# Reordering of operand splits at the start of the output projection, and of one probability-split stage in the forgetting-attention pair loop

A Trainium2 kernel in raw Bass, reviewed for correctness before it was run.

## The reference

~~~python
import math
import jax, jax.numpy as jnp
from jax import lax
import numpy as np
D_MODEL = 2048
BATCH = 1
SEQ = 512
DEPTH = 1
CHUNK = 64
MEM_LEN = 256
H_A = 16
HKV_A = 2
G_A = H_A // HKV_A
HD_A = 64
WINDOW = 128
W_CH = WINDOW // CHUNK
H_B = 16
HD_B = 64
QBLK = 128
H_C = 4
HD_C = 256
NUM_BUCKETS = 32
MAX_DISTANCE = 128
A_Q = H_A * HD_A
A_KV = HKV_A * HD_A
B_W = H_B * HD_B
C_W = H_C * HD_C
N_BRANCH = 3
BRANCH_W = 1024
LN_EPS = 1e-5
SPLIT_SIZES = (A_Q, A_KV, A_KV, A_Q,
               B_W, B_W, B_W, H_B, B_W,
               C_W, C_W,
               N_BRANCH * D_MODEL)
N_IN = sum(SPLIT_SIZES)
kernel_name = "hybrid_swa_sink_fox_memxattn_deepnorm"
def layer_norm(x, g, b):
    xf = x.astype(jnp.float32)
    mu = jnp.mean(xf, axis=-1, keepdims=True)
    var = jnp.mean(jnp.square(xf - mu), axis=-1, keepdims=True)
    y = (xf - mu) * lax.rsqrt(var + LN_EPS)
    return (y * g.astype(jnp.float32) + b.astype(jnp.float32)).astype(x.dtype)
def split_columns(t):
    idx = np.cumsum(SPLIT_SIZES)[:-1].tolist()
    return jnp.split(t, idx, axis=-1)
def t5_bucket(rel):
    nb = NUM_BUCKETS // 2
    max_exact = nb // 2
    ret = jnp.where(rel > 0, nb, 0)
    n = jnp.abs(rel)
    n_f = jnp.maximum(n, 1).astype(jnp.float32)
    large = max_exact + (jnp.log(n_f / max_exact) / math.log(MAX_DISTANCE / max_exact)
                         * (nb - max_exact)).astype(jnp.int32)
    large = jnp.minimum(large, nb - 1)
    return ret + jnp.where(n < max_exact, n, large)
def window_rel_bias(rel_table):
    kw = W_CH * CHUNK
    i = jnp.arange(CHUNK)[:, None]
    j = jnp.arange(kw)[None, :]
    rel = j - (W_CH - 1) * CHUNK - i
    return rel_table[t5_bucket(rel)]
def chunk_windows(t):
    bn, s, h, d = t.shape
    nc = s // CHUNK
    tc = t.reshape(bn, nc, CHUNK, h, d)
    parts = [jnp.pad(tc, ((0, 0), (lag, 0), (0, 0), (0, 0), (0, 0)))[:, :nc]
             for lag in range(W_CH - 1, -1, -1)]
    return jnp.concatenate(parts, axis=2)
def swa_sink_attention(q, k, v, sinks, rel_table):
    bn, s = q.shape[0], q.shape[1]
    nc = s // CHUNK
    kw = W_CH * CHUNK
    qc = q.reshape(bn, nc, CHUNK, HKV_A, G_A, HD_A)
    kwin = chunk_windows(k)
    vwin = chunk_windows(v)
    sc = jnp.einsum('bcqhgd,bckhd->bchgqk', qc, kwin).astype(jnp.float32) * (HD_A ** -0.5)
    bias = window_rel_bias(rel_table).astype(jnp.float32)
    bias = bias.transpose(2, 0, 1).reshape(HKV_A, G_A, CHUNK, kw)
    sc = sc + bias
    lag = (W_CH - 1) - jnp.arange(kw) // CHUNK
    valid = (jnp.arange(nc)[:, None] - lag[None, :]) >= 0
    sc = jnp.where(valid[None, :, None, None, None, :], sc, -jnp.inf)
    sink = sinks.astype(jnp.float32).reshape(HKV_A, G_A, 1, 1)
    m = jnp.maximum(jnp.max(sc, axis=-1, keepdims=True), sink)
    p = jnp.exp(sc - m)
    p = p / (jnp.sum(p, axis=-1, keepdims=True) + jnp.exp(sink - m))
    o = jnp.einsum('bchgqk,bckhd->bcqhgd', p.astype(v.dtype), vwin)
    return o.reshape(bn, s, A_Q)
def forgetting_attention(q, k, v, cum_logf):
    bn, s = q.shape[0], q.shape[1]
    key_pos = jnp.arange(s)
    def block(i):
        q0 = i * QBLK
        qb = lax.dynamic_slice_in_dim(q, q0, QBLK, axis=1)
        cq = lax.dynamic_slice_in_dim(cum_logf, q0, QBLK, axis=2)
        sc = jnp.einsum('bqhd,bkhd->bhqk', qb, k).astype(jnp.float32) * (HD_B ** -0.5)
        sc = sc + cq[..., :, None] - cum_logf[:, :, None, :]
        mask = (q0 + jnp.arange(QBLK))[:, None] >= key_pos[None, :]
        sc = jnp.where(mask[None, None], sc, -jnp.inf)
        p = jax.nn.softmax(sc, axis=-1)
        return jnp.einsum('bhqk,bkhd->bqhd', p.astype(v.dtype), v)
    out = lax.map(block, jnp.arange(s // QBLK))
    return out.transpose(1, 0, 2, 3, 4).reshape(bn, s, B_W)
def memory_attention(q, mk, mv):
    bn, s = q.shape[0], q.shape[1]
    sc = jnp.einsum('bqhd,bmhd->bhqm', q, mk).astype(jnp.float32) * (HD_C ** -0.5)
    p = jax.nn.softmax(sc, axis=-1)
    o = jnp.einsum('bhqm,bmhd->bqhd', p.astype(mv.dtype), mk * 0 + mv) if False else jnp.einsum('bhqm,bmhd->bqhd', p.astype(mv.dtype), mv)
    return o.reshape(bn, s, C_W)
def setup_inputs(seed: int = 0) -> dict:
    key = jax.random.key(seed)
    ks = jax.random.split(key, 16)
    beta = (8.0 * DEPTH) ** -0.25
    f32 = jnp.float32
    x = jax.random.normal(ks[0], (BATCH, SEQ, D_MODEL), f32)
    mem = jax.random.normal(ks[1], (BATCH, MEM_LEN, D_MODEL), f32)
    ln_in_g = 1.0 + 0.02 * jax.random.normal(ks[2], (D_MODEL,), f32)
    ln_in_b = 0.02 * jax.random.normal(ks[3], (D_MODEL,), f32)
    rel_table = 0.5 * jax.random.normal(ks[4], (NUM_BUCKETS, H_A), f32)
    col_scale = jnp.concatenate([
        jnp.ones((A_Q + A_KV,), f32), jnp.full((A_KV,), beta, f32), jnp.ones((A_Q + 2 * B_W,), f32),
        jnp.full((B_W,), beta, f32), jnp.ones((H_B + B_W + 2 * C_W + N_BRANCH * D_MODEL,), f32)])
    w_in = jax.random.normal(ks[5], (DEPTH, D_MODEL, N_IN), f32) * (D_MODEL ** -0.5) * col_scale
    b_gate = 0.02 * jax.random.normal(ks[6], (DEPTH, N_BRANCH, D_MODEL), f32)
    b_forget = jnp.linspace(1.0, 6.0, H_B, dtype=f32)[None, :] + 0.1 * jax.random.normal(ks[7], (DEPTH, H_B), f32)
    sinks = 0.5 * jax.random.normal(ks[8], (DEPTH, H_A), f32)
    mkv_scale = jnp.concatenate([jnp.ones((C_W,), f32), jnp.full((C_W,), beta, f32)])
    w_mem_kv = jax.random.normal(ks[9], (DEPTH, D_MODEL, 2 * C_W), f32) * (D_MODEL ** -0.5) * mkv_scale
    w_branch = jax.random.normal(ks[10], (DEPTH, N_BRANCH, BRANCH_W, D_MODEL), f32) * (BRANCH_W ** -0.5) * beta
    w_out = jax.random.normal(ks[11], (DEPTH, D_MODEL, D_MODEL), f32) * (D_MODEL ** -0.5) * beta
    ln_g = 1.0 + 0.02 * jax.random.normal(ks[12], (DEPTH, D_MODEL), f32)
    ln_b = 0.02 * jax.random.normal(ks[13], (DEPTH, D_MODEL), f32)
    return {"x": x, "mem": mem, "ln_in_g": ln_in_g, "ln_in_b": ln_in_b, "rel_table": rel_table,
            "w_in": w_in, "b_gate": b_gate, "b_forget": b_forget, "sinks": sinks,
            "w_mem_kv": w_mem_kv, "w_branch": w_branch, "w_out": w_out, "ln_g": ln_g, "ln_b": ln_b}
def reference(x, mem, ln_in_g, ln_in_b, rel_table, w_in, b_gate, b_forget, sinks,
              w_mem_kv, w_branch, w_out, ln_g, ln_b):
    alpha = (2.0 * DEPTH) ** 0.25
    bn, s = x.shape[0], x.shape[1]
    h = layer_norm(x, ln_in_g, ln_in_b)
    for l in range(DEPTH):
        proj = h @ w_in[l]
        (aq, ak, av, ag, bq, bk, bv, bf, bg, cq, cg, mg) = split_columns(proj)
        oa = swa_sink_attention(aq.reshape(bn, s, H_A, HD_A), ak.reshape(bn, s, HKV_A, HD_A),
                                av.reshape(bn, s, HKV_A, HD_A), sinks[l], rel_table)
        logf = jax.nn.log_sigmoid(bf.astype(jnp.float32) + b_forget[l].astype(jnp.float32))
        cum_logf = jnp.transpose(jnp.cumsum(logf, axis=1), (0, 2, 1))
        ob = forgetting_attention(bq.reshape(bn, s, H_B, HD_B), bk.reshape(bn, s, H_B, HD_B),
                                  bv.reshape(bn, s, H_B, HD_B), cum_logf)
        mkv = mem @ w_mem_kv[l]
        mk, mv = jnp.split(mkv, 2, axis=-1)
        oc = memory_attention(cq.reshape(bn, s, H_C, HD_C), mk.reshape(bn, MEM_LEN, H_C, HD_C),
                              mv.reshape(bn, MEM_LEN, H_C, HD_C))
        branches = (oa * jax.nn.silu(ag), ob * jax.nn.silu(bg), oc * jax.nn.silu(cg))
        merged = None
        for n in range(N_BRANCH):
            gate = jax.nn.sigmoid(mg[..., n * D_MODEL:(n + 1) * D_MODEL] + b_gate[l, n])
            term = gate * (branches[n] @ w_branch[l, n])
            merged = term if merged is None else merged + term
        y = merged @ w_out[l]
        h = layer_norm(alpha * h + y, ln_g[l], ln_b[l])
    return h
_drawn_inputs = setup_inputs
def setup_inputs(seed=0):
    import zlib
    import numpy as np
    out = dict(_drawn_inputs(seed))
    spreads = {}
    factors = {'mem': 8.0,
     'ln_in_g': 2.772,
     'ln_in_b': 2.939,
     'rel_table': 8.0,
     'b_gate': 8.0,
     'b_forget': 147.072,
     'sinks': 200.0,
     'w_mem_kv': 8.0,
     'ln_g': 24.551,
     'ln_b': 23.453}
    for name, (base, spread) in spreads.items():
        noise = np.random.default_rng([zlib.crc32(name.encode()), seed]).standard_normal(out[name].shape)
        drawn = base * np.exp(spread * noise) if base else spread * noise
        out[name] = __import__('jax').numpy.asarray(drawn.astype(out[name].dtype))
    for name, factor in factors.items():
        out[name] = (out[name] * factor).astype(out[name].dtype)
    return out
~~~

## The kernel before

This version passed the check below.

Parts that the change does not touch are left out, as marked.

~~~python
from contextlib import ExitStack
import concourse.bass as bass
from concourse import mybir
F32 = mybir.dt.float32
F32R = mybir.dt.float32r
BF16 = mybir.dt.bfloat16
ALU = mybir.AluOpType
ACT = mybir.ActivationFunctionType
AX = mybir.AxisListType
P = 128
D = 2048
SEQ = 512
MEM = 256
TT = SEQ // P
MT = MEM // P
KT = D // P
BW = 1024
BT = BW // P
HEADS = 16
PAIRS = HEADS // 2
HC = 4
WIN = 192
LN_EPS = 1e-5
ALPHA = 2.0 ** 0.25
NEG = -1e30
TOEP = 320
N_BRANCH = 3
AQ, AK, AV, AG = 0, 1024, 1152, 1280
BQ, BK, BV, BF, BG = 2304, 3328, 4352, 5376, 5392
CQ, CG, MG = 6416, 7440, 8464
RING = 4
LOOKAHEAD = 3
CW = 1024
CK = CW // P
KV_GROUPS = 2
CH_K = 0
CH_F = CH_K + 8 * HC
CH_C = CH_F + 2
CH_B = CH_C + 8 * HC
CH_P = CH_B + 2
CH_AV = CH_P + 4 * PAIRS
CH_A = CH_AV + 2
CH_M = CH_A + 4 * PAIRS
CH_OUT = CH_M + 4 * N_BRANCH * (D // 512)
CH_END = CH_OUT
JOB_K = 0
JOB_F = JOB_K + 4
JOB_C = JOB_F + 1
JOB_B = JOB_C + 4 * HC
JOB_P = JOB_B + 1
JOB_AV = JOB_P + 2 * PAIRS
JOB_A = JOB_AV + 1
JOB_END = JOB_A + 2 * PAIRS
FILL_K = 8
FILL_MK = FILL_K
FILL_H = FILL_MK + 4
FILL_C = FILL_H + KT
FILL_B = FILL_C + 2 * HC
FILL_KV = FILL_B + 8 * PAIRS
FILL_A = FILL_KV + 1
FILL_M = FILL_A + 4 * PAIRS
HALF = SEQ // 2
GROUPS = KV_GROUPS + 6
PRODUCTS = 7
G1, G5, G6, G2, G7, G3, G4 = range(PRODUCTS)
PIECES = PRODUCTS * BT
# ... lines 67 to 70 left out
LN_STEPS, F_STEPS, PRESET_STEPS = 4 * TT, 9, 4
OUT_STEPS = 12 + 4 * TT + 6
OUT_GROUPS = 2
DOUBLES = BT // 2
OUT_RING = 4
OUT_ORDER = (G1, G3, G5, G2, G6, G7, G4)
OUT_SEQ = [[(p, d) for p in OUT_ORDER for d in range(DOUBLES)] for g in range(OUT_GROUPS)]
OUT_SEQ[0][0:2 * DOUBLES] = [(p, d) for p in (G1, G3) for d in range(3)] + [(G1, 3), (G3, 3)]
OUT_POS = [{pd: n for n, pd in enumerate(seq)} for seq in OUT_SEQ]
def double(g, p, d):
    return PRODUCTS * DOUBLES * g + OUT_POS[g][p, d]
OUT_BASE = PIECES * GROUPS
LEFT_ORDER = [(p, d) for d in range(3) for p in (G5, G3)] + [(G1, d) for d in range(4)]
LEFT_ORDER += [(G3, 3), (G5, 3)] + [(p, d) for p in (G2, G6, G7) for d in range(4)]
LEFT_AT = {pd: n for n, pd in enumerate(LEFT_ORDER)}
H_FILLS = {21: (0, 1), 22: (2,), 23: (3, 4), 24: (5,), 25: (6, 7), 26: (8,), 27: (9, 10), 28: (11,),
           29: (12, 13), 30: (14, 15)}
SUMS_AT = {(0, 3): 0, (0, 6): 1, (1, 0): 2, (1, 3): 3, (1, 6): 4, (2, 0): 5, (2, 3): 6, (2, 6): 7}
RESIDUAL_AT = {2: (0, 1), 4: (2,), 5: (3,)}
# ... lines 90 to 103 left out
def program(nc, x, mem, ln_in_g, ln_in_b, rel_table, w_in, b_gate, b_forget, sinks,
# ... lines 105 to 109 left out
    r_dram = nc.dram_tensor("residual_scratch", (TT, P, D), F32, kind="Internal").ap()
    br_dram = nc.dram_tensor("branch_scratch", (N_BRANCH, BT, P, SEQ), F32, kind="Internal").ap()
    gate_dram = nc.dram_tensor("gate_scratch", (N_BRANCH, D // 512, TT, P, 512), F32, kind="Internal").ap()
    s_dram = nc.dram_tensor("sums_scratch", (2, 4, BT, P, HALF), F32R, kind="Internal").ap()
    a21_dram = nc.dram_tensor("h_quarter_scratch", (2, BT, P, HALF), F32R, kind="Internal").ap()
    kv_dram = nc.dram_tensor("keys_values_scratch", (2, TT, P, BW), F32, kind="Internal").ap()
    toep_rows = nc.dram_tensor("toeplitz_rows_scratch", (HEADS, TOEP), F32, kind="Internal").ap()
    toep = nc.dram_tensor("toeplitz_scratch", (HEADS, P, TOEP), F32, kind="Internal")
    cum_dram = nc.dram_tensor("cumlog_scratch", (HEADS, 3, SEQ), F32R, kind="Internal").ap()
# ... lines 119 to 121 left out
    H_HI, H_LO, RAW, W_HI, W_LO, BR_HI, BR_LO = 0, 32768, 65536, 81920, 98304, 114688, 131072
    R1 = 147456
    CONST = R1 + 32768
# ... lines 125 to 258 left out
    with ExitStack() as ctx:
        def bank(name):
            return ctx.enter_context(nc.psum_tensor(name, [P, 512], F32))
        def sem(name):
            return ctx.enter_context(nc.semaphore(name))
# ... lines 264 to 378 left out
        resid_loaded = [sem(f"resid_loaded{h}") for h in range(2)]
        m_summed = sem("merged_sums_ready")
        o_sum = {p: [sem(f"out_weight_sum{n}_{h}_ready") for h in range(2)] for n, p in ((1, G5), (2, G6))}
        o_sum[G7] = [sem("out_weight_sum3_ready")] * 2
# ... lines 383 to 393 left out
        def _(sp):
# ... lines 395 to 495 left out
            sp.wait_ge(lo_ready, CH_OUT)
            for d in range(DOUBLES):
                load_out("11", w_x, 0, 0, 0, d)
            sp.wait_ge(multiplied, CH_OUT)
            for d in range(DOUBLES):
                load_out("22", w_y, 0, 1, 1, d)
            for d in range(DOUBLES):
                load_out("21", w_z, 0, 1, 0, d)
            sp.wait_ge(o_sum[G4][0], 16 * DOUBLES)
            for d in range(DOUBLES):
                split_done(0, G6, d)
                load_out("11", w_x, 1, 0, 0, d)
            for d in range(DOUBLES):
                split_done(0, G7, d)
                load_out("22", w_y, 1, 1, 1, d)
            for d in range(DOUBLES):
                split_done(0, G4, d)
                load_out("21", w_z, 1, 1, 0, d)
# ... lines 514 to 516 left out
            for h in range(2):
                if h:
                    sp.wait_ge(pc_mult, OUT_BASE + double(1, G5, 3) + 1)
                sp.dma_start(resid[:, 2 * h:2 * h + 2, :], r_dram[2 * h:2 * h + 2].rearrange("t p d -> p t d"))\
                    .then_inc(resid_loaded[h], 16)
            sp.wait_ge(t_ready, t_index(GROUPS, 1, 2 * DOUBLES))
            split_done(1, G6, 3)
            sp.dma_start(g2_row[:, :], ln_g[0].partition_broadcast(P)).then_inc(rows2_loaded, 16)
# ... lines 525 to 532 left out
        def _(pe):
            def product(bank_out, slot, kk, k, hi, lo, first, last):
# ... lines 535 to 538 left out
                return pe.matmul(bank_out, wh, hi[:, k, :], start=False, stop=last)
            def chunk(c, per, i, job, jper, part, parts, hi, lo, width, between=None):
                b = job % 2
                if part == 0:
                    pe.wait_ge(acc_free[b], job // 2 + 1 + i * (jper // 2))
                pe.wait_ge(lo_ready, c + 1 + i * per)
                for kk in range(CK):
                    last = product(acc[b][:, 0:width], c % RING, kk, part * CK + kk, hi, lo,
                                   part == 0 and kk == 0, part == parts - 1 and kk == CK - 1)
                    if kk == CK - 1:
                        last.then_inc(multiplied, 1)
                    if between and kk in between:
                        between[kk]()
            def fill(f, i, per, tiles, done=None):
                if f >= 2:
                    pe.wait_ge(copied, f - 1 + i * per)
# ... lines 555 to 579 left out
            def turn_columns():
# ... lines 581 to 583 left out
                pe.matmul(sc[0][0:HEADS, 0:TOEP], table[:, :], onehot[:, :], start=True, stop=True)\
                    .then_inc(col_turned, 1)
            def mem_chunk(n, between=None):
                nb, kc = n // 8, n % 8
                banks = (acc[0], acc[1]) if nb % 2 == 0 else (sc[1], sc[2])
# ... lines 589 to 600 left out
                for kk in range(2):
# ... lines 602 to 612 left out
                    if kk == 1:
                        last.then_inc(multiplied, 1)
                    if between and kk in between:
                        between[kk]()
            pe.wait_ge(ident_made, 2)
            for n in range(8):
# ... lines 619 to 632 left out
            for n in range(3, 8 * HC):
                hooks = None
                if n == 5:
                    hooks = {1: turn_columns}
                if n in (9, 17):
                    f = FILL_MK + (n - 9) // 4
                    hooks = {0: lambda: fill_mk(f), 1: lambda: fill_mk(f + 1)}
                if n in H_FILLS:
                    k = H_FILLS[n][0]
                    hooks = {0: lambda: fill_h(k)}
                    if len(H_FILLS[n]) == 2:
                        hooks[1] = lambda: fill_h(k + 1)
                mem_chunk(n, hooks)
            pe.wait_ge(acc_free[JOB_F % 2], JOB_F // 2 + 1)
# ... lines 647 to 693 left out
            for p, n in ((G5, S1), (G6, S2), (G3, S4)):
                left[p] = [h_sum[:, n, v, :, :] for v in range(2)]
            def gate_product(g, p, banks, first, stop, between=None):
                hi, lo = left[p]
                for k in range(BT):
# ... lines 699 to 709 left out
                    last.then_inc(pc_mult, 1)
                    if between and k in between:
                        between[k]()
            def gate_group(g):
                a, b, c = (sc[0], sc[1]), (acc[0], acc[1]), (sc[2], ob)
# ... lines 715 to 717 left out
                if g == KV_GROUPS:
                    pe.wait_ge(a_negmax, 2 * PAIRS)
                gate_product(g, G1, z, True, False, a_end() if g == KV_GROUPS else None)
                if g in (0, KV_GROUPS):
                    for n in range(2):
# ... lines 723 to 752 left out
            def b_pass(i, last_pair=False):
                def b_scores_stage(hh):
# ... lines 755 to 766 left out
                    for qb, b, col in blocks:
# ... lines 768 to 773 left out
                        if qb != 0:
                            last.then_inc(b_scores, 1)
                def b_turn_stage(hh, key_blocks):
                    pe.wait_ge(b_probs, hh + 1 + 2 * i)
                    for kb in key_blocks:
                        fill(FILL_B + 4 * hh + kb, i, 8,
                             [((qb - kb) * P, b_p[:, q_off(qb) + kb * P:q_off(qb) + (kb + 1) * P])
                              for qb in range(kb, TT)])
                def b_values_stage(hh):
                    pe.wait_ge(copied, FILL_B + 4 * hh + 4 + 8 * i)
                    if hh == 0:
                        pe.wait_ge(v_ready, 1 + i)
                        if not last_pair:
                            pe.wait_ge(k_ready, 2 + i)
                    for kb in range(TT):
                        for part in (b_pth, b_ptl):
                            last = pe.matmul((ob, sc[2])[hh][:, kb * P:SEQ],
                                             b_v[:, kb, hh, :, :].rearrange("p x d -> p (x d)"),
                                             part[:, k_off(kb):k_off(kb + 1)],
                                             start=kb == 0 and part is b_pth,
                                             stop=kb == TT - 1 and part is b_ptl)
                    last.then_inc(b_o, 1)
                hooks = {0: {5: lambda: b_scores_stage(0)},
                         1: {7: lambda: b_scores_stage(1)},
                         2: {0: lambda: b_turn_stage(0, (0, 1)), 3: lambda: b_turn_stage(0, (2, 3)),
                             7: lambda: b_values_stage(0)},
                         3: {2: lambda: b_turn_stage(1, (0, 1)), 4: lambda: b_turn_stage(1, (2, 3)),
                             7: lambda: b_values_stage(1)}}
                if not last_pair:
                    hooks[2][1] = lambda: b_turn_k(2 + i)
                for s in range(4):
                    chunk(CH_P + s, 4, i, JOB_P + s // 2, 2, s % 2, 2, h_hi, h_lo, SEQ, hooks[s])
            pe.wait_ge(a21_loaded, 32)
            pe.wait_ge(ev_c12, 2 * KV_GROUPS + 2)
            chunk(CH_B, 0, 0, JOB_B, 0, 0, 2, h_hi, h_lo, SEQ)
            pe.wait_ge(ev_c11, 2 * KV_GROUPS)
            pe.wait_ge(ev_c21, 2 * KV_GROUPS + 2)
            chunk(CH_B + 1, 0, 0, JOB_B, 0, 1, 2, h_hi, h_lo, SEQ, {5: lambda: b_turn_k(1)})
            pe.wait_ge(made, 1)
            with pe.Fori(0, PAIRS - 1) as i:
                b_pass(i)
            b_pass(PAIRS - 1, True)
            def a_turn_v():
                pe.wait_ge(vt_ready, 1)
                fill(FILL_KV, 0, 0, [(t * P, a_vt[:, t * P:(t + 1) * P]) for t in range(TT)])
            for s in range(2):
                chunk(CH_AV + s, 0, 0, JOB_AV, 0, s, 2, h_hi, h_lo, SEQ)
# ... lines 821 to 856 left out
            def a_end():
                return {0: lambda: (a_turn_stage(PAIRS, 2), a_turn_stage(PAIRS, 3)),
                        1: lambda: a_values_stage(PAIRS, 1)}
            def a_last_hooks(i, g):
                return {0: {3: lambda: (a_turn_stage(i, 0), a_turn_stage(i, 1)),
                            7: lambda: (a_turn_stage(i, 2), a_turn_stage(i, 3))},
                        1: {3: lambda: a_values_stage(i, g)}}
            def a_pass(i, g, last_g):
                hooks = {0: {3: a_turn_v}} if last_g is None else a_last_hooks(i, last_g)
                hooks[2] = {2: lambda: a_scores_stage(i, g)}
                for s in range(4):
                    chunk(CH_A + s, 4, i, JOB_A + s // 2, 2, s % 2, 2, h_hi, h_lo, SEQ, hooks.get(s))
            pe.wait_ge(a_padded, 1)
            a_pass(0, 0, None)
            with pe.Fori(1, PAIRS // 2) as i:
                a_pass(i, 0, 0)
# ... lines 873 to 916 left out
            def out_double(g, p, d, banks, first, tiles=(0, 1)):
# ... lines 918 to 923 left out
                for j in range(2):
                    wh, wl = (o_ring[n % OUT_RING][:, v, j, :] for v in range(2))
                    for t in tiles:
# ... lines 927 to 931 left out
                        last = pe.matmul(banks[t][:, :], hi[:, j, tok], wh, start=False,
                                         stop=d == DOUBLES - 1 and j == 1, skip_group_check=True)
                if tiles[-1] == 1:
                    last.then_inc(pc_mult, 1)
                elif d == DOUBLES - 1:
                    last.then_inc(tile_done, 1)
            for g in range(OUT_GROUPS):
# ... lines 939 to 967 left out
            for t in range(2):
                for d in range(DOUBLES):
                    out_double(OUT_GROUPS - 1, G4, d, banks[G4], False, (t,))
        @block.scalar
        def _(act):
            def split_hi(c, per=0, i=0):
                n = c + LOOKAHEAD
                if isinstance(i, int) and (n + per * i >= CH_END or c + per * i < CH_B <= n + per * i
                                           or c + per * i < CH_M <= n + per * i):
                    return
                split_hi_now(n, per, i)
# ... lines 979 to 1147 left out
            def gate_group(g):
                z, y, x = gate_banks(g)
                for p in range(PRODUCTS):
                    for k in range(BT):
                        if p or k >= {0: RING, KV_GROUPS: 2}.get(g, 0):
                            piece_hi(g, p, k)
                        if g == KV_GROUPS and p == G1 and k == 5:
# ... lines 1155 to 1258 left out
            for s in range(2):
                split_hi(CH_AV + s)
            def a_pass(i, first, at_end=None):
                for s in range(4):
                    if s == 0 and first:
# ... lines 1264 to 1300 left out
                job_done(CH_A + 3, 4, i)
                act.wait_ge(gated, 2 * BT + i)
                tanh_half(JOB_A + 1, a_e[:, :])
            def first_pieces():
                piece_hi(KV_GROUPS, G1, 0)
                piece_hi(KV_GROUPS, G1, 1)
                a_probs_hi(PAIRS, (0, 1))
            a_pass(0, True)
            with act.Fori(1, PAIRS - 1) as i:
                a_pass(i, False)
            a_pass(PAIRS - 1, False, first_pieces)
            a_probs_hi(PAIRS, (2, 3))
            for g in range(KV_GROUPS, GROUPS):
                gate_group(g)
            for n in range(LOOKAHEAD):
                split_hi_now(CH_M + n)
            copy_c21(GROUPS - 1)
            def left_hi(p, d):
                if p == G1:
                    act.wait_ge(m_turned, 4 * d + 4)
                act.wait_ge(m_summed, d + 1 + (DOUBLES if p in (G2, G6, G7) else 0))
                hi, _, unsplit = left_tiles(p, d)
                act.activation(hi, unsplit, ACT.Copy).then_inc(m_hi_ready, 1)
            out_source = {G1: w_x, G5: w_x, G6: w_x, G3: w_y, G7: w_y, G2: w_z, G4: w_z}
            def double_hi(g, p, d):
                n = double(g, p, d)
                if p in (G1, G3, G2):
                    act.wait_ge(pc_loaded[{G1: "11", G3: "22", G2: "21"}[p]][d // 2], 32 * (GROUPS + g + 1))
                elif g and p in (G6, G4):
                    act.wait_ge(t_ready, t_index(GROUPS, 1, d) + (1 if p == G6 else 1 + DOUBLES))
                elif p in (G5, G6):
                    act.wait_ge(o_sum[p][d // 2], 32 * (g + 1))
                else:
                    act.wait_ge(o_sum[p][0], 16 * DOUBLES * (g + 1))
                if n >= OUT_RING:
                    act.wait_ge(pc_mult, OUT_BASE + n - OUT_RING + 1)
                act.activation(o_ring[n % OUT_RING][:, 0, :, :], out_source[p][:, 2 * d:2 * d + 2, :],
                               ACT.Copy).then_inc(pc_hi, 1)
            def turn_merged(nb, j):
                f = FILL_M + 4 * nb + j
                act.wait_ge(filled, f + 1)
# ... lines 1342 to 1346 left out
            for m in range(last_m + 1):
                nb, p = m // N_BRANCH, m % N_BRANCH
                for s in range(4):
# ... lines 1350 to 1363 left out
                    if m == last_m and s == 1:
                        double_hi(0, G1, 0)
                        double_hi(0, G1, 1)
                    if s == 2:
                        act.wait_ge(gate_biased, m + 1)
                        act.activation(gate[m % 2][:, :, :], gate[m % 2][:, :, :], ACT.Tanh, scale=0.5)\
                            .then_inc(gate_ready, 1)
            act.wait_ge(m_sum, 2 * TT * (D // 512 - 1) + TT)
            double_hi(0, G1, 2)
            job_done(CH_OUT - 1)
            left_hi(G1, 2)
            act.wait_ge(m_sum, 2 * TT * (D // 512))
            double_hi(0, G3, 0)
            turn_merged(D // 512 - 1, 0)
            turn_merged(D // 512 - 1, 1)
            double_hi(0, G3, 1)
            turn_merged(D // 512 - 1, 2)
            turn_merged(D // 512 - 1, 3)
            double_hi(0, G3, 2)
            left_hi(G1, 3)
            left_hi(G3, 3)
            left_hi(G5, 3)
            for g in range(OUT_GROUPS):
                z = out_pairs[g]
                for n, (p, d) in enumerate(OUT_SEQ[g]):
                    if g or n >= 6:
                        double_hi(g, p, d)
                    if g == 0:
                        late = {(G5, 2): (G2, 0), (G5, 3): (G2, 1), (G2, 0): (G2, 2), (G2, 1): (G2, 3)}
                        late.update({(G2, 2): (G6, 0), (G2, 3): (G6, 1), (G6, 0): (G6, 2), (G6, 1): (G6, 3)})
                        late.update({(G6, 2): (G7, 0), (G6, 3): (G7, 1), (G7, 0): (G7, 2), (G7, 1): (G7, 3)})
                        if (p, d) in late:
                            left_hi(*late[p, d])
                    z, x, y, w = out_pairs if g == 0 else out_pairs[1:] + out_pairs[0:1]
                    def copy_out(product, pair, buf, done, scale=1.0):
                        act.wait_ge(pc_mult, OUT_BASE + double(g, product, 3) + 1)
                        for t in range(2):
                            act.activation(buf[:, t, :], pair[t][:, :], ACT.Copy, scale=scale).then_inc(done, 1)
                    if (p, d) == (G2, 0):
                        if g:
                            act.wait_ge(st_c21, 16 * (GROUPS + 1))
                        copy_out(G1, z, o_s1, ev_s1)
                    if g and (p, d) == (G2, 1):
                        act.wait_ge(st_c12, 16 * (GROUPS + 1))
                        copy_out(G3, x, o_c12, ev_c12, -1.0)
                    if (p, d) == (G6, 0):
# ... lines 1410 to 1435 left out
        def _(dve):
            def split_lo(c, per=0, i=0):
                n = c + LOOKAHEAD
                if isinstance(i, int) and (n + per * i >= CH_END or c + per * i < CH_B <= n + per * i
                                           or c + per * i < CH_M <= n + per * i):
                    return
                split_lo_now(n, per, i)
# ... lines 1443 to 1612 left out
            for i in range(HC):
# ... lines 1614 to 1623 left out
                for s in range(8):
# ... lines 1625 to 1649 left out
                    if s == 5:
# ... lines 1651 to 1653 left out
                        for qt in range(TT):
                            last = dve.tensor_scalar(c_p[:, qt, :], c_p[:, qt, :], row_inv[:, qt:qt + 1],
                                                     None, ALU.mult)
                        last.then_inc(c_probs, 1)
                    split_lo(CH_C + s, 8, i)
# ... lines 1659 to 1716 left out
            def gate_group(g):
                table = first_sums if g in (0, KV_GROUPS) else sums_in
                z, y, x = gate_banks(g)
                for p in range(PRODUCTS):
                    for k in range(BT):
                        if p or k >= {0: RING, KV_GROUPS: 2}.get(g, 0):
                            piece_lo(g, p, k)
                        if g == KV_GROUPS and p == G1 and k in (6, 7):
# ... lines 1725 to 1780 left out
            def b_pass(i, last_pair=False):
# ... lines 1782 to 1789 left out
                        last.then_inc(b_negmax, 1)
                def b_normalise(hh):
                    dve.wait_ge(b_exp, 4 * hh + 4 + 8 * i)
                    steps.mark(dve.reciprocal(row_inv[:, 4 * hh:4 * hh + 4], row_sum[:, 4 * hh:4 * hh + 4]))
                    steps.settle()
                    for qb in range(TT):
                        p = b_p[:, q_off(qb):q_off(qb + 1)]
                        last = dve.tensor_scalar(p, p, row_inv[:, 4 * hh + qb:4 * hh + qb + 1], None,
                                                 ALU.mult)
                    last.then_inc(b_probs, 1)
                def b_probs_lo(hh, key_blocks):
                    for kb in key_blocks:
                        f = FILL_B + 4 * hh + kb
                        rng = slice(k_off(kb), k_off(kb + 1))
                        dve.wait_ge(b_pt_hi, 2 * HC + 4 * hh + kb + 1 + 8 * i)
                        dve.tensor_tensor(b_ptl[:, rng], tp[f % 2][:, 0:(TT - kb) * P],
                                          b_pth[:, rng].bitcast(F32), ALU.subtract).then_inc(copied, 1)
                for s in range(4):
                    if s == 3:
                        b_probs_lo(1, (0, 1))
                    if s == 1:
                        b_max(0)
                        b_normalise(0)
                    if s == 2:
                        b_max(1)
                        b_probs_lo(0, (0, 1))
                        if not last_pair:
                            k_lo(2 + i)
                        b_probs_lo(0, (2, 3))
                        b_normalise(1)
                    split_lo(CH_P + s, 4, i)
                    if s == 1:
                        dve.wait_ge(b_v_hi, 1 + i)
                        dve.tensor_tensor(b_v[:, :, :, 1, :], b_v_raw[:, :, :, 1, :],
                                          b_v[:, :, :, 0, :].bitcast(F32), ALU.subtract).then_inc(v_ready, 1)
                    if s == 2 and not last_pair:
                        q_lo(2 + i, acc[JOB_P % 2], acc_free[JOB_P % 2])
                b_probs_lo(1, (2, 3))
                silu(JOB_P + 1, 2, i, b_e[:, :], b_e[:, :], 2 * HC + 1 + i, steps)
                silu_done(JOB_P + 1, 2, i)
                dve.wait_ge(br_stored, 16 * HC + 16 * i)
                for hh in range(2):
                    half = slice(hh * 64, hh * 64 + 64)
                    dve.wait_ge(b_part_ready, hh + 1 + 2 * i)
                    dve.tensor_tensor(b_sum[half, :], (ob, sc[2])[hh][0:64, :], b_part[:, hh, :], ALU.add)\
                        .then_inc(b_summed, 1)
                dve.wait_ge(b_summed, 2 + 2 * i)
                dve.tensor_tensor(b_sum[:, :], b_sum[:, :], b_e[:, :], ALU.mult).then_inc(gated, 1)
                steps.close()
            with dve.Fori(0, PAIRS - 1) as i:
                b_pass(i)
            b_pass(PAIRS - 1, True)
            dve.memset(a_p[:, :, :, 0:64], 0.0).then_inc(a_padded, 1)
            for s in range(2):
                split_lo(CH_AV + s)
            score_banks = ((sc[0], sc[1]), (sc[2], ob))
            def a_probs_lo(i, tiles):
                for t in tiles:
# ... lines 1848 to 1852 left out
            def a_probs_stage(i, steps):
                for tp2 in range(2):
# ... lines 1855 to 1881 left out
                    steps.mark(dve.tensor_tensor(e, heads_sink, m, ALU.subtract))
                    steps.mark(dve.tensor_scalar(m, m, -1.0, None, ALU.mult))
                    steps.settle()
                    dve.sem_inc(a_negmax, 1)
            def a_normalise(i, steps):
                for tp2 in range(2):
# ... lines 1888 to 1893 left out
                    for t in (2 * tp2, 2 * tp2 + 1):
                        first = 64 if t == 0 else 0
                        for hh in range(2):
                            p = a_p[:, t, hh, 64 + first:2 * P]
                            last = dve.tensor_scalar(p, p, row_inv[:, 2 * t + hh:2 * t + hh + 1], None,
                                                     ALU.mult)
                        last.then_inc(a_probs, 1)
            def a_pass(i, first, at_end=None):
                steps = Steps(dve, dve_heads, 21, i, base=HC * (3 + TT))
                for s in range(4):
# ... lines 1904 to 1949 left out
            def add_branch(m):
# ... lines 1951 to 1959 left out
                    if t < TT - 1:
                        dve.wait_ge(m_done, (TT - 1) * m + t + 1)
                    else:
                        job_done(CH_M + 4 * m + 3)
                    dst = sums if p == 0 else gate[m % 2]
                    dve.scalar_tensor_tensor(out=dst[:, t, :], in0=gate[m % 2][:, t, :], scalar=1.0,
                                             in1=m_banks[(TT * m + t) % 6][:, :], op0=ALU.add,
                                             op1=ALU.mult).then_inc(m_free, 1)
                if m == last_m:
                    left_lo(G1, 2)
                if p:
                    dve.wait_ge(m_free, TT * (m + 1))
                    for t in range(TT):
                        done = 2 * TT * nb + TT * (p - 1) + t
                        if p == 2:
                            dve.wait_ge(m_sum, done - TT + 1)
                        dve.tensor_tensor(sums[:, t, :], sums[:, t, :], gate[m % 2][:, t, :], ALU.add)\
                            .then_inc(m_sum, 1)
            last_m = N_BRANCH * (D // 512) - 1
            steps = Steps(dve, dve_once, OUT_STEPS, base=LN_STEPS + F_STEPS + PRESET_STEPS)
            def merged_sums(d):
                a11, a21 = merged[:, 4 * d:4 * d + 2, 0:HALF], merged[:, 4 * d:4 * d + 2, HALF:SEQ]
                a12, a22 = merged[:, 4 * d + 2:4 * d + 4, 0:HALF], merged[:, 4 * d + 2:4 * d + 4, HALF:SEQ]
                s1, s4 = (s[:, 1, 2 * d:2 * d + 2, :] for s in (m_s1_raw, m_s4_raw))
                dve.wait_ge(m_turned, 4 * d + 4)
                steps.mark(dve.tensor_tensor(s1, a22, a21, ALU.subtract))
                steps.settle()
                steps.mark(dve.tensor_tensor(a21, a11, a21, ALU.subtract))
                steps.settle()
                steps.mark(dve.tensor_tensor(s4, a21, a22, ALU.add))
                steps.settle()
                dve.tensor_tensor(s4, s4, a12, ALU.subtract).then_inc(m_summed, 1)
            def merged_s2(d):
                s3, a22 = merged[:, 4 * d:4 * d + 2, HALF:SEQ], merged[:, 4 * d + 2:4 * d + 4, HALF:SEQ]
                dve.scalar_tensor_tensor(out=m_s2_raw[:, 1, 2 * d:2 * d + 2, :], in0=a22, scalar=-1.0, in1=s3,
                                         op0=ALU.mult, op1=ALU.subtract).then_inc(m_summed, 1)
            def left_lo(p, d):
                dve.wait_ge(m_hi_ready, LEFT_AT[p, d] + 1)
                hi, lo, unsplit = left_tiles(p, d)
                dve.tensor_tensor(lo, unsplit, hi.bitcast(F32), ALU.subtract).then_inc(m_ready, 1)
            out_source = {G1: w_x, G5: w_x, G6: w_x, G3: w_y, G7: w_y, G2: w_z, G4: w_z}
            def double_lo(g, p, d):
                n = double(g, p, d)
                dve.wait_ge(pc_hi, OUT_BASE + n + 1)
                hi, lo = (o_ring[n % OUT_RING][:, v, :, :] for v in range(2))
                dve.tensor_tensor(lo, out_source[p][:, 2 * d:2 * d + 2, :], hi.bitcast(F32), ALU.subtract)\
                    .then_inc(pc_lo, 1)
            for m in range(last_m + 1):
                nb, p = m // N_BRANCH, m % N_BRANCH
                for s in range(4):
# ... lines 2010 to 2015 left out
                    if m == last_m - 1 and s < 3:
                        merged_sums(s)
                    if m == last_m - 1 and s == 3:
                        for d in range(2):
                            left_lo(G5, d)
                            left_lo(G3, d)
                    if m == last_m and s == 0:
                        left_lo(G5, 2)
                        left_lo(G3, 2)
                    if m == last_m and s == 1:
                        left_lo(G1, 0)
                        left_lo(G1, 1)
                    if m == last_m and s >= 2:
                        double_lo(0, G1, s - 2)
                    if s == 1:
                        gate_rows(m)
            double_lo(0, G1, 2)
            add_branch(last_m)
            double_lo(0, G3, 0)
            double_lo(0, G3, 1)
            merged_sums(3)
            double_lo(0, G3, 2)
            left_lo(G1, 3)
            left_lo(G3, 3)
            left_lo(G5, 3)
            def stats_tile(t, q):
                steps.mark(dve.bn_stats(stats2[:, t, q, :], resid[:, t, 512 * q:512 * (q + 1)]))
            def moments(t):
                steps.settle()
                dve.bn_aggr(mv[:, t, :], stats2[:, t, :, :]).then_inc(var_ready, 1)
            def centre(t, cols):
                dve.wait_ge(var_ready, TT + t + 1)
                dve.wait_ge(rows2_loaded, 32)
                z = resid[:, t, cols]
                return dve.scalar_tensor_tensor(out=z, in0=z, scalar=mv[:, t, 0:1], in1=g2_row[:, cols],
                                                op0=ALU.subtract, op1=ALU.mult)
            def add_rows(t, quarter, what, op):
                rows = resid[:, t, quarter * 512:(quarter + 1) * 512]
                return dve.tensor_tensor(rows, rows, what, op)
            def multiplied_through(g, p):
                dve.wait_ge(pc_mult, OUT_BASE + double(g, p, DOUBLES - 1) + 1)
            def quarter_11():
                w = out_pairs[3]
                multiplied_through(0, G2)
                dve.wait_ge(ev_s1, 2 * GROUPS + 2)
# ... lines 2061 to 2077 left out
                w = out_pairs[3]
                multiplied_through(0, G7)
                dve.wait_ge(ev_c12, 2 * GROUPS + 4)
                for t in range(2):
                    dve.scalar_tensor_tensor(out=o_v[:, t, :], in0=w[t][:, :], scalar=-1.0,
                                             in1=o_v[:, t, :], op0=ALU.mult, op1=ALU.subtract)\
                        .then_inc(ev_c22, 1)
            def quarter_21():
                z = out_pairs[0]
                multiplied_through(0, G4)
                dve.wait_ge(ev_s5, 2 * GROUPS + 4)
                for t in range(2):
                    dve.tensor_tensor(o_s1[:, t, :], z[t][:, :], o_s1[:, t, :], ALU.add).then_inc(ev_c21, 1)
            late = {(G5, 2): (G2, 0), (G5, 3): (G2, 1), (G2, 0): (G2, 2), (G2, 1): (G2, 3)}
            late.update({(G2, 2): (G6, 0), (G2, 3): (G6, 1), (G6, 0): (G6, 2), (G6, 1): (G6, 3)})
            late.update({(G6, 2): (G7, 0), (G6, 3): (G7, 1), (G7, 0): (G7, 2), (G7, 1): (G7, 3)})
            for g in range(OUT_GROUPS):
                for n, (p, d) in enumerate(OUT_SEQ[g]):
                    if g == 0 and p == G5:
                        merged_s2(d)
                    if g or n >= 6:
                        double_lo(g, p, d)
                    if g == 0 and (p, d) in late:
                        left_lo(*late[p, d])
                    if g == 0 and (p, d) == (G6, 3):
                        quarter_11()
                    if g == 0 and (p, d) == (G7, 3):
                        third_sum()
                    if g == 0 and (p, d) == (G4, 0):
                        quarter_12()
                    if g == 0 and (p, d) == (G4, 3):
                        quarter_22()
                    if g == 0:
                        continue
                    if (p, d) == (G1, 3):
                        quarter_21()
                    rows = slice(2 * d, 2 * d + 2)
                    if p == G5:
                        dve.wait_ge(pc_lo, OUT_BASE + double(1, G5, d) + 1)
                        dve.tensor_tensor(w_x[:, rows, :], w_x[:, rows, :], w_y[:, rows, :], ALU.add)\
                            .then_inc(t_ready, 1)
# ... lines 2119 to 2170 left out
        def _(pool):
# ... lines 2172 to 2193 left out
            for t in range(TT):
                pool.wait_ge(var_ready, t + 1)
                pool.tensor_scalar(small[:, 2, t:t + 1], mv[:, t, 1:2], LN_EPS, None, ALU.add)\
                    .then_inc(pool_step, 1)
                pool.wait_ge(pool_step, 5 + t + 1)
# ... lines 2199 to 2441 left out
            def rstd(t):
                pool.wait_ge(var_ready, TT + t + 1)
                pool.tensor_scalar(small[:, 2, t:t + 1], mv[:, t, 1:2], LN_EPS, None, ALU.add)\
                    .then_inc(pool_step, 1)
                pool.wait_ge(pool_step, 5 + TT + t + 1)
# ... lines 2447 to 2462 left out
_INS = ["x", "mem", "ln_in_g", "ln_in_b", "rel_table", "w_in", "b_gate", "b_forget", "sinks",
# ... lines 2464 to 2477 left out
def kernel(**inputs):
# ... lines 2479 to 2483 left out
    for name in _INS + ["bucket_onehot"]:
        a = np.ascontiguousarray(_bucket_onehot() if name == "bucket_onehot" else inputs[name])
        arrays[f"in_{name}"] = a
        args.append(nc.dram_tensor(f"in_{name}", a.shape, mybir.dt.from_np(a.dtype),
                                   kind="ExternalInput").ap())
    args.append(nc.dram_tensor("out", (1, SEQ, D), F32, kind="ExternalOutput").ap())
# ... lines 2490 to 2493 left out
~~~

## The change

The change shortens waits at the hand-over from the branch merge to the Strassen-style output product. The last G1 left operand is split as soon as its transposes are in, without waiting for the merged sums, and the weight doubles (G1, 3) and (G3, 3) are split before the main output loop. On the vector engine this work, except the double (G3, 3), goes into the gap between the second and third merged-sum steps. In the forgetting-attention pass, the last two low-part probability blocks are computed before the weight split, and their transposes on the tensor engine move one product later.

~~~diff
--- before.py
+++ after.py
@@ -796,9 +796,9 @@
                 hooks = {0: {5: lambda: b_scores_stage(0)},
                          1: {7: lambda: b_scores_stage(1)},
                          2: {0: lambda: b_turn_stage(0, (0, 1)), 3: lambda: b_turn_stage(0, (2, 3)),
                              7: lambda: b_values_stage(0)},
-                         3: {2: lambda: b_turn_stage(1, (0, 1)), 4: lambda: b_turn_stage(1, (2, 3)),
+                         3: {2: lambda: b_turn_stage(1, (0, 1)), 5: lambda: b_turn_stage(1, (2, 3)),
                              7: lambda: b_values_stage(1)}}
                 if not last_pair:
                     hooks[2][1] = lambda: b_turn_k(2 + i)
                 for s in range(4):
@@ -1317,9 +1317,10 @@
             copy_c21(GROUPS - 1)
             def left_hi(p, d):
                 if p == G1:
                     act.wait_ge(m_turned, 4 * d + 4)
-                act.wait_ge(m_summed, d + 1 + (DOUBLES if p in (G2, G6, G7) else 0))
+                else:
+                    act.wait_ge(m_summed, d + 1 + (DOUBLES if p in (G2, G6, G7) else 0))
                 hi, _, unsplit = left_tiles(p, d)
                 act.activation(hi, unsplit, ACT.Copy).then_inc(m_hi_ready, 1)
             out_source = {G1: w_x, G5: w_x, G6: w_x, G3: w_y, G7: w_y, G2: w_z, G4: w_z}
             def double_hi(g, p, d):
@@ -1380,14 +1381,16 @@
             turn_merged(D // 512 - 1, 2)
             turn_merged(D // 512 - 1, 3)
             double_hi(0, G3, 2)
             left_hi(G1, 3)
+            double_hi(0, G1, 3)
             left_hi(G3, 3)
+            double_hi(0, G3, 3)
             left_hi(G5, 3)
             for g in range(OUT_GROUPS):
                 z = out_pairs[g]
                 for n, (p, d) in enumerate(OUT_SEQ[g]):
-                    if g or n >= 6:
+                    if g or n >= 8:
                         double_hi(g, p, d)
                     if g == 0:
                         late = {(G5, 2): (G2, 0), (G5, 3): (G2, 1), (G2, 0): (G2, 2), (G2, 1): (G2, 3)}
                         late.update({(G2, 2): (G6, 0), (G2, 3): (G6, 1), (G6, 0): (G6, 2), (G6, 1): (G6, 3)})
@@ -1806,8 +1809,9 @@
                                           b_pth[:, rng].bitcast(F32), ALU.subtract).then_inc(copied, 1)
                 for s in range(4):
                     if s == 3:
                         b_probs_lo(1, (0, 1))
+                        b_probs_lo(1, (2, 3))
                     if s == 1:
                         b_max(0)
                         b_normalise(0)
                     if s == 2:
@@ -1823,9 +1827,8 @@
                         dve.tensor_tensor(b_v[:, :, :, 1, :], b_v_raw[:, :, :, 1, :],
                                           b_v[:, :, :, 0, :].bitcast(F32), ALU.subtract).then_inc(v_ready, 1)
                     if s == 2 and not last_pair:
                         q_lo(2 + i, acc[JOB_P % 2], acc_free[JOB_P % 2])
-                b_probs_lo(1, (2, 3))
                 silu(JOB_P + 1, 2, i, b_e[:, :], b_e[:, :], 2 * HC + 1 + i, steps)
                 silu_done(JOB_P + 1, 2, i)
                 dve.wait_ge(br_stored, 16 * HC + 16 * i)
                 for hh in range(2):
@@ -1976,16 +1979,18 @@
                         dve.tensor_tensor(sums[:, t, :], sums[:, t, :], gate[m % 2][:, t, :], ALU.add)\
                             .then_inc(m_sum, 1)
             last_m = N_BRANCH * (D // 512) - 1
             steps = Steps(dve, dve_once, OUT_STEPS, base=LN_STEPS + F_STEPS + PRESET_STEPS)
-            def merged_sums(d):
+            def merged_sums(d, between=None):
                 a11, a21 = merged[:, 4 * d:4 * d + 2, 0:HALF], merged[:, 4 * d:4 * d + 2, HALF:SEQ]
                 a12, a22 = merged[:, 4 * d + 2:4 * d + 4, 0:HALF], merged[:, 4 * d + 2:4 * d + 4, HALF:SEQ]
                 s1, s4 = (s[:, 1, 2 * d:2 * d + 2, :] for s in (m_s1_raw, m_s4_raw))
                 dve.wait_ge(m_turned, 4 * d + 4)
                 steps.mark(dve.tensor_tensor(s1, a22, a21, ALU.subtract))
                 steps.settle()
                 steps.mark(dve.tensor_tensor(a21, a11, a21, ALU.subtract))
+                if between:
+                    between()
                 steps.settle()
                 steps.mark(dve.tensor_tensor(s4, a21, a22, ALU.add))
                 steps.settle()
                 dve.tensor_tensor(s4, s4, a12, ALU.subtract).then_inc(m_summed, 1)
@@ -2032,12 +2037,15 @@
             double_lo(0, G1, 2)
             add_branch(last_m)
             double_lo(0, G3, 0)
             double_lo(0, G3, 1)
-            merged_sums(3)
-            double_lo(0, G3, 2)
-            left_lo(G1, 3)
+            def first_needed():
+                double_lo(0, G3, 2)
+                left_lo(G1, 3)
+                double_lo(0, G1, 3)
+            merged_sums(3, first_needed)
             left_lo(G3, 3)
+            double_lo(0, G3, 3)
             left_lo(G5, 3)
             def stats_tile(t, q):
                 steps.mark(dve.bn_stats(stats2[:, t, q, :], resid[:, t, 512 * q:512 * (q + 1)]))
             def moments(t):
@@ -2094,9 +2102,9 @@
             for g in range(OUT_GROUPS):
                 for n, (p, d) in enumerate(OUT_SEQ[g]):
                     if g == 0 and p == G5:
                         merged_s2(d)
-                    if g or n >= 6:
+                    if g or n >= 8:
                         double_lo(g, p, d)
                     if g == 0 and (p, d) in late:
                         left_lo(*late[p, d])
                     if g == 0 and (p, d) == (G6, 3):
~~~

## The check

The check is the build for the chip, then a run in the instruction-level simulator with its race detector on. The run must end, and the outputs must be finite and agree with the reference within bounds. The ways it can end:

A. it passes
B. a data race: two accesses to the same memory (SBUF, PSUM or DRAM) that nothing orders, a PSUM bank conflict among them
C. a semaphore race: a wait that different increments can meet, or an increment or clear that is not ordered with a wait and can change what the wait sees
D. deadlock or hang: instructions wait on each other for ever, whether the build finds the cycle, the simulator stops, or the run times out
E. NaN or inf turns up in an output or on the way
F. wrong values: finite, but they differ from the reference by more than the check allows
G. a read of memory that was never written or still holds another tile's data, or an access out of bounds
H. the build refuses the kernel: no space, an operand or instruction that the hardware rules do not allow, or a check of the builder such as low-precision accumulation
I. the chip stops the program with an error

## The review, before the run

**Order of the new waits at the output start (most exposed to a cycle).** `OUT_SEQ[0]` begins (G1,0) (G1,1) (G1,2) (G3,0) (G3,1) (G3,2) (G1,3) (G3,3), so the hoisted doubles are n = 6 and 7.
- Scalar order is now `double_hi` n=5, `left_hi(G1,3)`, n=6, `left_hi(G3,3)`, n=7, `left_hi(G5,3)`.
- Vector order is n=3, n=4, two steps of `merged_sums(3)`, n=5, `left_lo(G1,3)`, n=6, the last two steps, `left_lo(G3,3)`, n=7, `left_lo(G5,3)`.
- `left_lo(G1,3)` waits `m_hi_ready` 10. Its producer now waits only `m_turned` 16, which the scalar engine's own turns supply. With the old `m_summed` 4 wait this placement would have been a cycle, and the `else` removes it.
- `double_hi` n=6 waits `pc_mult` OUT_BASE+3, so double 2 must be multiplied. Its low part and left tile (G1,2) are issued in `double_lo(0, G1, 2)` and `add_branch(last_m)`, both earlier.
- `double_hi` n=7 waits OUT_BASE+4, which is double 3 = (G3,0). Its low part precedes `merged_sums(3)`, and left (G3,0) is long done.
- `left_hi(G3,3)` waits `m_summed` 4. The vector engine reaches that after n=6, which the scalar engine has already supplied.
- No cycle appears. The tensor engine's exact sequence is not shown; its waits are assumed to be per double.

**Counts.** `n >= 8` on both engines matches eight hoisted doubles, so `pc_hi` and `pc_lo` still rise in `double()` order. `m_hi_ready` and `m_ready` keep `LEFT_ORDER`: (G1,3), (G3,3), (G5,3) at indices 9, 10, 11. `merged_sums` still makes three marks per call, so the 12 in `OUT_STEPS` holds.

**Dropped `m_summed` wait, G1 d = 0..2.** (G5,d) and (G3,d) precede them in `LEFT_ORDER`, so the scalar engine has already seen `m_summed` 3. Only d = 3 changes.

**G1 d = 3 memory.** The scalar engine reads a11 (rows 12–13, columns 0:HALF) while the vector engine writes a21 (same rows, HALF:SEQ). The bytes are disjoint but interleaved by row, so only a detector that compares bounding ranges would object. Both engines read a11 together, which is harmless. The high tile must be apart from what `merged_sums(3)` touches; `left_tiles` is not shown, so this is inferred.

**`left_lo(G1,3)` before the settle.** If the low part overwrites a11 in place, the write follows the unsettled `a21 = a11 - a21` read on the same in-order engine. That is write-after-read. The passing code already does this in `a_probs_stage`: `e = heads_sink - m` is followed by an in-place scale of `m` with no settle between. The read-after-write hazard, which the Trainium skill's VectorE page says program order does not cover, remains settled: `a21` is settled before `s4` reads it.

**Ring slots.** n=6 uses slot 2 and n=7 slot 3. The `pc_mult` waits cover doubles 2 and 3, the previous owners. `w_x` and `w_y` rows 6:8 are guarded by the same `pc_loaded` waits as before.

**Forgetting-attention pass.** The only work that `b_probs_lo(1,(2,3))` passes is `split_lo(CH_P + 3)`, which makes chunk CH_P+6, needed in the next pass. The tensor engine reaches product 5 of chunk CH_P+3 without it. Fill kb=2 needs the copy of kb=0, and kb=3 that of kb=1; both come from `b_probs_lo(1,(0,1))`. The vector engine then waits `b_pt_hi`, whose scalar producer should not need that later `lo_ready`. `copied` order is unchanged, `b_values_stage(1)` still waits for all four copies, and `tp[f % 2]` reuse stays guarded in `fill`.

**PSUM and numerics.** No bank assignment, accumulation start flag or arithmetic operand changes.

**Least trust:** `left_hi(G1, 3)` running beside `merged_sums(3)`, because the tile layout is hidden.

A 80%, B 9%, C 1%, D 6%, E 0.5%, F 2%, G 0.5%, H 0.5%, I 0.5%

Forecast: A.

## The result

The version passed the check. It also gave the right result on a Trainium2 chip.

## An earlier try

An earlier version of this change deadlocked:

~~~text
DeadlockException: Deadlock detected!
simulate(): machine quiescent with 18 timeline(s) still parked — deadlock:
  core 0 I-11045: parked on SemWait { wait: SyncWait { sync_type: semaphore, id: 240, ant_name: Some("merged_sums_ready"), wait_mode: sem_ge_imm, wait_value: Some(4), wait_reg: None }, receive_overhead_ns: 8 }
  core 0 I-11047: parked on DeviceAcquire { device: Engine { engine: Activation, component: WAIT_STAGE }, role: OTHER, parts: DeviceParts { mask: 65535, mode: 0 } }
  core 0 I-14490: parked on SemWait { wait: SyncWait { sync_type: semaphore, id: 236, ant_name: Some("merged_hi_ready"), wait_mode: sem_ge_imm, wait_value: Some(10), wait_reg: None }, receive_overhead_ns: 7 }
  core 0 I-14492: parked on DeviceAcquire { device: Engine { engine: DVE, component: WAIT_STAGE }, role: OTHER, parts: DeviceParts { mask: 65535, mode: 0 } }
  core 0 I-14494: parked on DeviceAcquire { device: Engine { engine: DVE, component: WAIT_STAGE }, role: OTHER, parts: DeviceParts { mask: 65535, mode: 0 } }
  core 0 I-14496: parked on DeviceAcquire { device: Engine { engine: DVE, component: WAIT_STAGE }, role: OTHER, parts: DeviceParts { mask: 65535, mode: 0 } }
[cut]
~~~

From that version to this one:

~~~diff
--- before.py
+++ after.py
@@ -1312,19 +1312,20 @@
             a_probs_hi(PAIRS, (2, 3))
             for g in range(KV_GROUPS, GROUPS):
                 gate_group(g)
             for n in range(LOOKAHEAD):
                 split_hi_now(CH_M + n)
             copy_c21(GROUPS - 1)
             def left_hi(p, d):
                 if p == G1:
                     act.wait_ge(m_turned, 4 * d + 4)
-                act.wait_ge(m_summed, d + 1 + (DOUBLES if p in (G2, G6, G7) else 0))
+                else:
+                    act.wait_ge(m_summed, d + 1 + (DOUBLES if p in (G2, G6, G7) else 0))
                 hi, _, unsplit = left_tiles(p, d)
                 act.activation(hi, unsplit, ACT.Copy).then_inc(m_hi_ready, 1)
             out_source = {G1: w_x, G5: w_x, G6: w_x, G3: w_y, G7: w_y, G2: w_z, G4: w_z}
             def double_hi(g, p, d):
                 n = double(g, p, d)
                 if p in (G1, G3, G2):
                     act.wait_ge(pc_loaded[{G1: "11", G3: "22", G2: "21"}[p]][d // 2], 32 * (GROUPS + g + 1))
                 elif g and p in (G6, G4):
                     act.wait_ge(t_ready, t_index(GROUPS, 1, d) + (1 if p == G6 else 1 + DOUBLES))
~~~

## Which parts matter

Each of these was run through the same check:

- the change without its part at lines 800 to 800 (from `3: {2: lambda: b_turn_stage(1, (0, 1)), 4: lambda: b_turn_stage(1, (2,`) of the kernel before: passed the check
- the change without its part at lines 1321 to 1385 (from `act.wait_ge(m_summed, d + 1 + (DOUBLES if p in (G2, G6, G7) else 0))`) of the kernel before: deadlocked ("DeadlockException: Deadlock detected! / simulate(): machine quiescent with 20 timeline(s) still parked — deadlock: /   core 0 I-11045: parked on SemWait { wait: SyncWait { sync_type: semaphore, id: 240, ant_name: Some("merged_sums_ready"), wait_mode: sem_ge_imm, wait_value: Some(4), wait_reg: None }, receive_overhead_ns: 8 }")
- the change without its part at lines 1389 to 1810 (from `if g or n >= 6:`) of the kernel before: deadlocked ("DeadlockException: Deadlock detected! / simulate(): machine quiescent with 24 timeline(s) still parked — deadlock: /   core 0 I-12471: parked on SemWait { wait: SyncWait { sync_type: semaphore, id: 165, ant_name: Some("b_attended_v_lo_ready"), wait_mode: sem_ge_reg, wait_value: None, wait_reg: Some("DVE_tmp_12468") }, receive_overhead_ns: 7 }")

## Why

**The output start: the cycle that one `else` removes.** The count first.
- `merged_sums(0)` to `merged_sums(2)` raise `m_summed` to 3. Only the last line of `merged_sums(3)` makes the fourth increment.
- `LEFT_ORDER` puts (G1, 3) at index 9, so `left_lo(G1, 3)` waits for `m_hi_ready` 10.

In code order the vector engine runs two steps of `merged_sums(3)`, then `between()`: `double_lo(0, G3, 2)`, `left_lo(G1, 3)`, `double_lo(0, G1, 3)`. Only after that come the settle, the `s4` steps and the fourth `m_summed`. The scalar engine runs `double_hi(0, G3, 2)`, then `left_hi(G1, 3)`, which makes the tenth `m_hi_ready`.

In the earlier try `left_hi(G1, 3)` still waited for `m_summed` 4. The vector engine waited for the scalar engine's tenth increment, and the scalar engine for an increment further down the vector engine's own program. The tool shows both ends: `"merged_sums_ready"` with `wait_value: Some(4)` and `"merged_hi_ready"` with `wait_value: Some(10)`. That try differs from this version only by the `else`, so the pair decides it.

The run without lines 1321 to 1385 parks on the same wait. It also drops the two hoisted `double_hi` calls, so by itself it isolates less.

**Why the wait could go.** `merged_sums` reads a11 and writes a21, s1 and s4, so the G1 operand, taken to be a11 since `left_tiles` is not shown, needs only the transposes, guarded by `act.wait_ge(m_turned, 4 * d + 4)`. The race detector found nothing, which covers the scalar split `left_hi(G1, 3)` against `merged_sums(3)` in the hidden layout for this run.

**What had to stay outside `first_needed`.** `left_lo(G3, 3)` needs a scalar split that still waits for `m_summed` 4. `double_lo(0, G3, 3)` needs a `double_hi` issued after that split. Either one inside `between()` would bring the same cycle back (not run).

**Hoisted doubles and the ring.** `OUT_SEQ[0]` puts (G1, 3) and (G3, 3) at n = 6 and 7. Both engines issue them once and continue at `n >= 8`. Ring slots 2 and 3 are released by `pc_mult` OUT_BASE+3 and +4, for doubles whose low parts come earlier on the vector engine. Leaving `n >= 6` on the scalar engine alone would issue the two doubles twice (not run alone).

**The attention pass.** The run without lines 1389 to 1810 also loses the new `b_probs_lo(1, (2, 3))` call, while the old one stays deleted. By the code, `copied` then stops two short of what `b_values_stage(1)` awaits. The parked wait, `b_attended_v_lo_ready` from a vector-engine register, fits a later wait on that head's result, though the definition of that semaphore is left out. That run shows the call must exist, not where it must stand, and says nothing about the `n >= 8` edit.

Moving the tensor-engine hook from product 4 to 5 is not needed to pass the check: the version without it passed.

**Not settled:** the speed gained, the vector-engine move tested alone, and the tensor-engine waits in the lines left out.

## On a chip

The chip run gave the right result, so for the reported run the question is closed. A right result does not prove the ordering under other timing. The Trainium skill's VectorE page says program order on that engine does not make a read-after-write safe, so the kept `steps.settle()` between writing `a21` and reading it for `s4` still carries weight. That page measured the stale read between consecutive instructions, which is what the calls of `merged_sums` without `between` have there; in `merged_sums(3)` the moved work now stands between the two, and one intervening instruction removed the stale read in the measured cases.

## The review in hindsight

The forecast was right, and the step that decided it is confirmed by the earlier try: "With the old `m_summed` 4 wait this placement would have been a cycle, and the `else` removes it." The review got there by placing `left_lo(G1,3)` before the fourth `m_summed` in the vector engine's order and counting `m_hi_ready` to 10. The tool's parked waits show the same two numbers.

The statement that d = 3 is the only case where the dropped wait matters also holds by `LEFT_ORDER`. The place it trusted least, the scalar split beside `merged_sums(3)`, drew no race. It rested on a layout left out above, and the review said so.

One gap is that the review did not say which neighbouring calls had to stay out of `first_needed`, though its own ordering implied that (G3, 3) did. The 6% on deadlock was reasonable with the tensor-engine waits hidden.

## What to carry to other kernels

When work is moved into the middle of a routine, list every wait in the moved work and follow each to its producer. If that producer waits for an increment the routine makes further down, the two engines deadlock, as the earlier try did.
A wait stricter than the data needs can be harmless until code is reordered around it, so check which bytes it really protects before keeping or dropping it.
When one part of a move is undone, check that the work still happens exactly once, because such a run may hang for a missing call and not for its position.
